# A change to a kernel

A Trainium2 kernel in raw Bass. Each change is traced through the code before it is run; then its result is given, and at the end why.

## The inputs

From the reference program:

~~~python
D_MODEL = 1024
BATCH = 1
SEQ = 512
DEPTH = 2
GLA_HEADS = 4
GLA_DK = 64
GLA_DV = 128
GLA_RANK = 16
GLA_TAU = 16.0
GLA_CHUNK = 64
DIFF_HEADS = 4
DIFF_DH = 64
DIFF_DV = 2 * DIFF_DH
Q_BLOCK = 128
REL_BUCKETS = 32
REL_MAX_DIST = 128
N_GROUPS = 4
EXPERTS_PER_GROUP = 8
N_EXPERTS = N_GROUPS * EXPERTS_PER_GROUP
TOP_K = 2
D_EXPERT = D_MODEL // 2
RMS_EPS = 1e-6
GLA_QK_W = GLA_HEADS * GLA_DK
GLA_V_W = GLA_HEADS * GLA_DV
DIFF_QK_W = DIFF_HEADS * 2 * DIFF_DH
DIFF_V_W = DIFF_HEADS * DIFF_DV
IN_SPLITS = (GLA_QK_W, GLA_QK_W, GLA_V_W, GLA_V_W, GLA_RANK, GLA_RANK,
             DIFF_QK_W, DIFF_QK_W, DIFF_V_W, D_MODEL, D_MODEL)
D_IN = GLA_QK_W * 2 + GLA_V_W * 2 + GLA_RANK * 2 + DIFF_QK_W * 2 + DIFF_V_W + D_MODEL * 2
HEAD_DIM = 64
D_MIX = D_MODEL
N_Q_HEADS = 8
N_KV_HEADS = 2
GQA_GROUP = N_Q_HEADS // N_KV_HEADS
ATTN_W = N_Q_HEADS * HEAD_DIM
KV_W = N_KV_HEADS * HEAD_DIM
N_SG_HEADS = 4
SG_W = N_SG_HEADS * HEAD_DIM
SG_CHUNK = 128
N_CONV_GROUPS = 4
def setup_inputs(seed=0):
    out = dict(first_inputs(seed))
    for name, value in second_inputs(seed + 1).items():
        if name != "x":
            out[name + "_2"] = value
    return out
def setup_inputs(seed=0):
    import zlib
    import numpy as np
    out = dict(_drawn_inputs(seed))
    spreads = {}
    factors = {'gla_b_up': 4.742,
     'gla_norm_g': 3.679,
     'diff_qnorm_g': 7.592,
     'diff_knorm_g': 8.0,
     'diff_lambda': 5.028,
     'diff_subnorm_g': 3.385,
     'b_router_group': 8.0,
     'b_router_expert': 5.876,
     'norm1_g_2': 3.873,
     'q_norm_g_2': 8.0,
     'k_norm_g_2': 8.0,
     'sg_norm_g_2': 8.0,
     'norm2_g_2': 5.01}
    for name, (base, spread) in spreads.items():
        noise = np.random.default_rng([zlib.crc32(name.encode()), seed]).standard_normal(out[name].shape)
        drawn = base * np.exp(spread * noise) if base else spread * noise
        out[name] = __import__('jax').numpy.asarray(drawn.astype(out[name].dtype))
    for name, factor in factors.items():
        out[name] = (out[name] * factor).astype(out[name].dtype)
    return out
~~~

## The kernel

This version passes the check below. Parts that the changes do not touch are left out, as marked.

~~~python
import math
from contextlib import ExitStack
import numpy as np
import concourse.bass as bass
from concourse import mybir
ALU = mybir.AluOpType
ACT = mybir.ActivationFunctionType
F32R = mybir.dt.float32r
F32 = mybir.dt.float32
I32 = mybir.dt.int32
AX_X = mybir.AxisListType.X
P = 128
D = 1024
KD = D // P
SEQ = 512
# ... lines 16 to 21 left out
BUCKETS, HEADS = 32, 4
NEXP, NGRP, EPG = 32, 4, 8
# ... lines 24 to 28 left out
KF = DFF // P
RING = 6
# ... lines 31 to 38 left out
BLOCKS = NEXP + EXTRA
# ... lines 40 to 58 left out
    def __init__(self, sem, per, credit=0):
        self.sem, self.per, self.credit, self.given = sem, per, credit, 0
    def more(self, k=1):
        self.given += k
        return k
    def at(self, step, n):
        return step * self.per + (self.credit + n)
class Tickets:
    def __init__(self, order, done, freed):
        self.index = {name: n for n, (name, *_) in enumerate(order)}
        self.order, self.done, self.freed = order, done, freed
        count, last, self.nth, self.banks, self.priors = {}, {}, {}, {}, {}
# ... lines 71 to 80 left out
    def done_at(self, step, name):
        return self.done.at(step, self.index[name] + 1)
    def by(self, name):
        return self.freed[self.order[self.index[name]][1]]
    def freed_at(self, step, name):
        return self.by(name).at(step, self.nth[name])
# ... lines 87 to 152 left out
def order_b():
# ... lines 154 to 169 left out
    t += [(("wo", m), "V") for m in range(KD)] + [(("n2",), "V"), (("nb", 1), "V")]
# ... lines 171 to 173 left out
    return t
UPS = [(2 * n, 2) for n in range(KF // 2 - 1)] + [(KF - 2, 1), (KF - 1, 1)]
def blocks_b():
    b = [(("in", 1), ("su", 1), 0), (("in", 0), ("q", 3), 1), (("in", 3), ("cx", 1), 2), (("in", 2), ("cb", 1), 0)]
    b += [(("wo", 0), ("wo", 3), 1), (("wo", 1), ("wo", 7), 2)]
# ... lines 179 to 185 stand in the diff
    return {"up": lambda j: 2 * P * UPS[j][1] * KD, "dn": lambda j: KF * P}.get(name[0], lambda j: SLOT)(name[1])
class Ring:
    def __init__(self, blocks):
        self.blocks = blocks
        self.at = {b[0]: n for n, b in enumerate(blocks)}
    def slot(self, name):
        return self.blocks[self.at[name]][2]
    def reader_before(self, name):
# ... lines 194 to 196 left out
        before = [last for _, last, s, _ in self.blocks[:n] if s == self.slot(name)]
        return before[-1] if before else None
    def landed(self, step, name, doubled):
        def upto(last):
            return 16 * sum(2 if b[0][0] in doubled else 1 for b in self.blocks[:last + 1] if b[2] == self.slot(name))
        return step * upto(len(self.blocks)) + upto(self.at[name])
    def reader_last(self, slot):
        return [last for _, last, s, _ in self.blocks if s == slot][-1]
# ... lines 205 to 207 left out
def program(nc, ctx, inp, out):
# ... lines 209 to 213 left out
    xT = sb("xT", [P, KD, SEQ])
    at = nc.sbuf_base
    hT = sb("hT", [P, KD, SEQ])
    h_low = nc.alloc_sbuf_tensor_at("s_h_low", [P, KD, SEQ], F32R, offset=at)
    at = nc.sbuf_base
    ring = sb("ring", [P, RING, SLOT])
    parts = nc.alloc_sbuf_tensor_at("s_parts", [P, RING, SLOT], F32R, offset=at)
    at = nc.sbuf_base
    U = sb("units", [P, 32, 512])
    hid_low = nc.alloc_sbuf_tensor_at("s_hid_low", [P, KF, 512], F32R, offset=at)
    units_high = nc.alloc_sbuf_tensor_at("s_units_high", [P, 6, 512], F32R, offset=at + 26 * 2048)
    T = sb("temps", [P, 4, 512])
    aT = sb("aT", [P, 2, NT, P])
    ident = sb("ident", [P, P])
    ones = sb("ones", [P, P])
# ... lines 229 to 260 left out
    gv = U[:, 4:8]
# ... lines 262 to 267 left out
    dq = U[:, 28:32]
    dk = U[:, 20:24]
    dv = U[:, 0:4]
# ... lines 271 to 273 left out
    mrg = [U[:, 16 + k, :] for k in range(4)] + [U[:, 20, :], U[:, 21, :], T[:, 2, :], T[:, 3, :]]
# ... lines 275 to 309 left out
    squares_1 = [U[:, 22 + k, :] for k in range(4)] + [T[:, k, :] for k in range(4)]
    squares_2 = [U[:, 7 + k, :] for k in range(KD)]
    up_t = U[:, 22:26]
    hid = U[:, 0:22]
    mix = [bq[:, i, :] for i in range(4)] + [su[:, i, :] for i in range(2)] + [cb[:, i, :] for i in range(2)]
# ... lines 315 to 320 stand in the diff
    PB = {"f0": 0, "f1": 44, "f2": 88, "n1": 132, "n2": 140, "qn": 148, "kn": 149, "cw": 150}
    NPB = (88, 68)
    ta, tb = order_a(), order_b()
    def counts(order, who):
        return sum(w == who for _, w, *_ in order)
    def sig(name, per, credit=0):
        return Signal(sem(name), per, credit)
    TA = Tickets(ta, sig("a_tickets_done", len(ta)),
                 {"V": sig("a_freed_by_vector", counts(ta, "V"), 1), "A": sig("a_freed_by_scalar", counts(ta, "A"))})
    TB = Tickets(tb, sig("b_tickets_done", len(tb), len(tb)),
                 {"V": sig("b_freed_by_vector", counts(tb, "V"), KD), "A": sig("b_freed_by_scalar", counts(tb, "A"))})
    RA, RB = Ring(blocks_a()), Ring(blocks_b())
    weights_in_a = [sem(f"a_weights_slot{s}") for s in range(RING)]
# ... lines 334 to 343 left out
    x_squared = sig("a_x_squared", 2 * KD)
# ... lines 345 to 348 left out
    weights_high_a, weights_low_a = sig("a_weights_high", len(SPLIT_A)), sig("a_weights_low", len(SPLIT_A))
# ... lines 350 to 353 left out
    keys_queries_decayed = sig("a_keys_queries_decayed", 8)
    end_keys_made = sig("a_chunk_end_keys", 4)
    head_squared = sig("a_head_squared", 16)
    head_normed = sig("a_head_normed", 16)
    lambda_dots, lambda_exp = sig("a_lambda_dots", 1), sig("a_lambda_exp", 1)
# ... lines 359 to 364 stand in the diff
    selected = sig("a_selected", 1)
    routed, more_blocks = sig("a_routed", 1), sig("a_more_blocks", 1)
    h2_stored = [sig(f"a_h2_stored{u}", 32) for u in range(2)]
    y_loaded = [sig(f"a_y_loaded{u}", 64) for u in range(2)]
    y_summed = sig("a_y_summed", NT)
# ... lines 370 to 406 left out
    def slot_view(s, k, n):
        return ring[:, s, 0:k * n].rearrange("p (k n) -> p k n", k=k)
    def wview(R, name, k, n):
        return slot_view(R.slot(name), k, n)
    def flat(units):
        return units.rearrange("p a s -> p (a s)")
    def tok(t, n=1):
        return slice(t * P, (t + n) * P)
    block = ctx.enter_context(nc.Block())
    @block.sync
    def _(sp):
        def kn(w, c0, n):
            return w.rearrange("(k p) n -> p k n", p=P)[:, :, c0:c0 + n]
        for t in range(NT):
            sp.dma_start(flat(hT[:, 2 * t:2 * t + 2]), inp["x"][0, tok(t), :]).then_inc(x_in[t], 16)
        sp.wait_ge(cells_zero, 1)
        def source_a(name, l):
# ... lines 424 to 426 left out
            if kind == "lr":
                return KD, 32, kn(inp["w_in"][l], C_LR, 32)
            if kind in ("ya", "yb"):
                return 4, D, kn(inp["w_branch_a" if kind == "ya" else "w_branch_b"][l], 0, D)
            if kind == "wo":
                return KD, 512, kn(inp["w_out"][l], 512 * j, 512)
# ... lines 433 to 443 stand in the diff
                if j < 2:
                    sp.dma_start(slot_view(s, 4, D), kn(inp["w_expert_in"][l, e], 0, D)[:, 4 * j:4 * j + 4, :]).then_inc(weights_in_m[s], 16)
                else:
                    sp.dma_start(slot_view(s, 4, D), kn(inp["w_expert_out"][l, e], 0, D)).then_inc(weights_in_m[s], 16)
        with sp.Fori(0, DEPTH) as l:
            settle(sp)
            before = sp.value_load(cells[0:1, 0:1], min_val=0, max_val=BLOCKS)
            for name, *_ in RA.blocks:
                s = RA.slot(name)
                reader = RA.reader_before(name)
                if reader is None:
                    sp.wait_ge(freed_in_m[s % 3].sem, freed_in_m[s % 3].at(before * 2, s // 3 - 1))
                else:
                    sp.wait_ge(TA.done.sem, TA.done_at(l, reader))
                settle(sp)
                if name[0] == "rt":
                    v = slot_view(s, KD, 36)
                    sp.dma_start(v[:, :, 0:4], kn(inp["w_router_group"][l], 0, 4)).then_inc(weights_in_a[s], 16)
                    sp.dma_start(v[:, :, 4:36], kn(inp["w_router_expert"][l], 0, 32)).then_inc(weights_in_a[s], 16)
# ... lines 463 to 470 stand in the diff
            with sp.Fori(0, ahead) as pair:
                for u in range(2):
                    e = sp.value_load(block_expert[0:1, bass.ds(2 * pair + (2 + u), 1)], min_val=0, max_val=NEXP - 1)
                    expert(l, before * 2 + (2 * pair + 2), e, u, False)
        total = sp.value_load(cells[0:1, 0:1], min_val=0, max_val=BLOCKS)
        with sp.Fori(0, DEPTH) as l:
            for name, *_ in RB.blocks:
                s = RB.slot(name)
                reader = RB.reader_before(name)
                if reader is None:
                    sp.wait_ge(freed_in_m[s % 3].sem, freed_in_m[s % 3].at(total * 2, s // 3 - 1))
                    settle(sp)
                    sp.wait_ge(TB.done.sem, l * TB.done.per + (TB.index[RB.reader_last(s)] + 1))
                else:
                    sp.wait_ge(TB.done.sem, TB.done_at(l, reader))
                settle(sp)
                j = name[1]
                if name[0] in ("in", "wo"):
                    src = inp["w_in_2" if name[0] == "in" else "w_out_2"][l]
                    sp.dma_start(slot_view(s, KD, 512), kn(src, 512 * j, 512)).then_inc(weights_in_b[s], 16)
                elif name[0] == "up":
                    i, n = UPS[j]
                    v = slot_view(s, KD, 2 * P * n)
                    for c in range(2):
                        sp.dma_start(v[:, :, P * n * c:P * n * c + P * n], kn(inp["ffn_w_up_2"][l], DFF * c + P * i, P * n)).then_inc(weights_in_b[s], 16)
                else:
                    sp.dma_start(slot_view(s, KF, P), kn(inp["ffn_w_down_2"][l], P * j, P)).then_inc(weights_in_b[s], 16)
        for t in range(NT):
            sp.wait_ge(out_copied, 2 * (t + 1))
            sp.dma_start(out[0, tok(t), :], flat(hT[:, 2 * t:2 * t + 2])).then_inc(out_stored, 16)
        sp.wait_ge(out_stored, 16 * NT)
    @block.gpsimd
    def _(pool):
# ... lines 504 to 510 left out
        pool.dma_start(U[0:BUCKETS, 2, 0:HEADS], inp["rel_bias"]).then_inc(setup_d, 16)
# ... lines 512 to 556 left out
        def rows(src):
            return src.rearrange("(k p) -> k p", p=P)
        def small(signal, dst, src):
            pool.dma_start(dst, src).then_inc(signal.sem, signal.more(16))
        with pool.Fori(0, DEPTH) as l:
            settle(pool)
            before = pool.value_load(cells[0:1, 0:1], min_val=0, max_val=BLOCKS)
# ... lines 564 to 573 left out
            def low_part(n):
                size = KD * 2 * RANK if n == 0 else SLOT
                s = RA.slot(SPLIT_A[n])
                pool.wait_ge(weights_high_a.sem, weights_high_a.at(l, n + 1))
                settle(pool)
                pool.tensor_tensor(parts[:, s, 0:size], ring[:, s, 0:size], parts[:, 4 + n % 2, 0:size].bitcast(F32),
                                   ALU.subtract).then_inc(weights_low_a.sem, weights_low_a.more())
            for n in range(7):
                low_part(n)
            for h in range(HEADS):
                if h >= 2:
                    low_part(5 + h)
                if h < 2:
                    pool.wait_ge(TA.done.sem, TA.done_at(l, ("o", 1, 1)))
                else:
                    pool.wait_ge(TA.by(("L", NT * (h - 1) - 1, 1)).sem, TA.freed_at(l, ("L", NT * (h - 1) - 1, 1)))
                settle(pool)
                row = rel_dram[h, 0:1, P - 1:P - 1 + REL_W]
                small(relm_in[h], relm[h % 2], bass.AP(tensor=row.tensor, offset=row.offset, ap=[[REL_N - 1, P], [1, REL_W]]))
            low_part(9)
            pool.wait_ge(TA.done.sem, TA.done_at(l, ("L", HEADS * NT - 1, 1)))
# ... lines 595 to 601 stand in the diff
                pool.dma_start(h2_rows[tok(t), :], h2t[t % 2]).then_inc(h2_stored[t % 2].sem, h2_stored[t % 2].more(16))
            for u in range(2):
                pool.wait_ge(h2_stored[u].sem, h2_stored[u].at(l, 32))
            pool.wait_ge(routed.sem, routed.at(l, 1))
            settle(pool)
# ... lines 607 to 628 left out
            for u in range(2):
                pool.wait_ge(m_scattered[u], (before + ahead) * 16 + 48)
            for t in range(NT):
                if t >= 2:
                    pool.wait_ge(TA.done.sem, TA.done_at(l, ("yt", 2 * t - 3)))
# ... lines 634 to 636 left out
        with pool.Fori(0, DEPTH) as l:
# ... lines 638 to 648 left out
            def low_part(n):
                s, size = RB.slot(SPLIT_B[n]), size_b(SPLIT_B[n])
                pool.wait_ge(weights_high.sem, weights_high.at(l, n + 1))
                settle(pool)
                pool.tensor_tensor(parts[:, s, 0:size], ring[:, s, 0:size], parts[:, 4 + n % 2, 0:size].bitcast(F32),
                                   ALU.subtract).then_inc(weights_low.sem, weights_low.more())
# ... lines 655 to 668 left out
    def _(pe):
        def mm(o, lhsT, rhs, start, stop):
            return pe.matmul(o, lhsT=lhsT, rhs=rhs, start=start, stop=stop)
# ... lines 672 to 683 left out
        for j in range(8):
            if j % 2 == 0:
                pe.wait_ge(x_in[j // 2], 16)
            rows = flat(hT[:, 2 * (j // 2):2 * (j // 2) + 2])
# ... lines 688 to 699 left out
        pe.wait_ge(setup_a, 1 + HEADS)
        with pe.Fori(0, DEPTH) as l:
            pe.wait_ge(TA.freed["V"].sem, TA.freed["V"].at(l, 0))
            settle(pe)
            before = pe.value_load(cells[0:1, 0:1], min_val=0, max_val=BLOCKS)
            def opened(name):
                prior = TA.prior(name)
                if prior:
                    pe.wait_ge(TA.by(prior).sem, TA.freed_at(l, prior))
                return psum[:, TA.bank(name), :]
            def done(last):
                last.then_inc(TA.done.sem, TA.done.more())
            def fm(name, w, c0, rhs, kn):
                o = opened(name)
                for k in range(kn):
                    last = mm(o, w[:, k, c0:c0 + P], rhs[:, k, :], k == 0, k == kn - 1)
                done(last)
            def block_parts(name):
                n = SPLIT_A.index(name)
                pe.wait_ge(weights_high_a.sem, weights_high_a.at(l, n + 1))
                pe.wait_ge(weights_low_a.sem, weights_low_a.at(l, n + 1))
                return slot_parts(4 + n % 2), slot_parts(RA.slot(name))
            def fm_parts(name, w, c0):
                o = opened(name)
                done(of_parts(o, lambda a, k: w[a][:, k, c0:c0 + P], lambda b, k: h_parts[b][:, k, :]))
# ... lines 725 to 735 stand in the diff
                pe.wait_ge(head_squared.sem, head_squared.at(l, k + 1))
                done(mm(o, m[:], (T if k < 12 else on_temps)[:, k % 2, :], True, True))
            sumsq(("n1",), x_squared, 0)
            def ada(j):
                o = opened(("ada", j))
                pe.wait_ge(weights_in_a[RA.slot(("ada", j))], RA.landed(l, ("ada", j), ("rt",)))
                w = wview(RA, ("ada", j), KD, 512)
                for k in range(KD):
                    for c in range(4):
                        last = mm(o[32 * c:32 * c + 32, 0:P], cact[:, k, 32 - j:64 - j], w[:, k, tok(c)], k == 0, k == KD - 1)
                done(last)
            def turn_ada(half, last):
                o = opened(("adt", half))
# ... lines 749 to 752 left out
            o = opened(("par",))
# ... lines 754 to 762 left out
            for p in range(2):
                for d in range(2):
                    o = opened(("z", d, p))
                    pe.wait_ge(TA.by(("lr",)).sem, TA.freed_at(l, ("lr",)))
# ... lines 767 to 780 left out
            def chunk_kv(p):
                for d in range(2):
                    pe.wait_ge(TA.by(("kt", p, d)).sem, TA.freed_at(l, ("kt", p, d)))
                    pe.wait_ge(TA.by(("gv", 3)).sem, TA.freed_at(l, ("gv", 3)))
                    for j in range(4):
                        o = opened(("kv", p, d, j))
                        for k in kv_chunks(j):
                            n, c = (k if d == 0 else NCH - 1 - k), (k % 4) // 2
                            rows = slice(64 * (n % 2), 64 * (n % 2) + 64)
                            last = mm(o[:, 256 * c:256 * c + 256], kendT[rows, d, n // 2, :], gv[rows, n // 2, 256 * p:256 * p + 256], True, True)
                        done(last)
            def scores(p):
                pe.wait_ge(keys_queries_decayed.sem, keys_queries_decayed.at(l, 4 * p + 4))
                for hh in range(2):
                    rows = slice(64 * hh, 64 * hh + 64)
# ... lines 796 to 802 left out
            def outputs(p):
                for hh in range(2):
                    rows = slice(64 * hh, 64 * hh + 64)
# ... lines 806 to 850 left out
            for i in range(HEADS * NT + 2):
                if i < HEADS * NT:
                    h, t = divmod(i, NT)
                    for c in range(2):
                        rows = slice(64 * c, 64 * c + 64)
                        o = opened(("L", i, c))
                        if i == 0 and c == 0:
                            pe.wait_ge(head_normed.sem, head_normed.at(l, 12))
                        done(mm(o, dq[rows, h, tok(t)], dk[rows, h, :], True, True))
                if i >= 2:
# ... lines 861 to 866 left out
                    else:
                        if m == 0:
                            pe.wait_ge(weights_in_a[RA.slot(("ya",))], RA.landed(l, ("ya",), ("rt",)))
# ... lines 870 to 872 left out
                    for k in range(NT):
                        last = pe.transpose(o[:, tok(k)], pe_[:, j % 2, 0, tok(k)], ident[:])
                    done(last)
                    if j % NT == NT - 1:
                        h = j // NT
                        o = opened(("pv", h))
                        pe.wait_ge(TA.by(("T", j)).sem, TA.freed_at(l, ("T", j)))
                        pe.wait_ge(TA.by(("dv", 3)).sem, TA.freed_at(l, ("dv", 3)))
                        for k in range(NT):
                            last = mm(o, dv[:, k, P * h:P * h + P], wT[:, k, :], k == 0, k == NT - 1)
# ... lines 883 to 886 left out
            for h in range(HEADS):
                if h == 0:
                    w = block_parts(("gb", 0))
                fm_parts(("gb", h), w, P * h)
                head_sumsq(("on", h), 12 + h, ones)
# ... lines 892 to 911 stand in the diff
            pe.wait_ge(h_ready.sem, h_ready.at(l, 2 * KD))
            for t in range(NT):
                for k in range(KD):
                    last = mm(o[:, 36 * t:36 * t + 36], hT[:, k, tok(t)], w[:, k, :], k == 0, k == KD - 1)
            done(last)
            for i in range(2 * NT):
                o = opened(("tm", i))
                for f in range(4):
                    last = pe.transpose(o[:, tok(f)], hT[:, 4 * (i % 2) + f, tok(i // 2)], ident[:])
                done(last)
            o = opened(("pos",))
            pe.wait_ge(selected.sem, selected.at(l, 1))
            for t in range(NT):
                for q in range(t):
                    mm(o[:, NEXP * t:NEXP * t + NEXP], ones[:], selS[:, q, :], q == 0, False)
                mm(o[:, NEXP * t:NEXP * t + NEXP], tri[:], selS[:, t, :], t == 0, True)
            for t in range(NT):
                last = mm(o[:, P:P + NEXP], ones[:], selS[:, t, :], t == 0, t == NT - 1)
# ... lines 930 to 999 left out
        with pe.Fori(0, DEPTH) as l:
            pe.wait_ge(TB.freed["V"].sem, TB.freed["V"].at(l, 0))
            def opened(name):
                prior = TB.prior(name)
                if prior:
                    pe.wait_ge(TB.by(prior).sem, TB.freed_at(l, prior))
                return psum[:, TB.bank(name), :]
            def done(last):
                last.then_inc(TB.done.sem, TB.done.more())
            def block_parts(name):
                n = SPLIT_B.index(name)
                pe.wait_ge(weights_high.sem, weights_high.at(l, n + 1))
                pe.wait_ge(weights_low.sem, weights_low.at(l, n + 1))
                k = KF if name[0] == "dn" else KD
                return tuple(parts[:, s, 0:size_b(name)].rearrange("p (k n) -> p k n", k=k) for s in (4 + n % 2, RB.slot(name)))
# ... lines 1015 to 1097 left out
            for j in range(PAIRS + 3):
                if j < PAIRS:
# ... lines 1100 to 1105 left out
                    for c in range(2):
                        rows = slice(64 * c, 64 * c + 64)
# ... lines 1108 to 1202 left out
    def _(ve):
# ... lines 1204 to 1218 left out
        with ve.Fori(0, DEPTH) as l:
# ... lines 1220 to 1223 left out
            def done(name):
                ve.wait_ge(TA.done.sem, TA.done_at(l, name))
                return psum[:, TA.bank(name), :]
# ... lines 1227 to 1233 left out
            before = ve.value_load(cells[0:1, 0:1], min_val=0, max_val=BLOCKS)
# ... lines 1235 to 1268 left out
            for k in range(KD):
                ve.wait_ge(h_high_a.sem, h_high_a.at(l, k + 1))
                ve.tensor_tensor(h_low[:, k, :], hT[:, k, :], h_hi[:, k, :].bitcast(F32), ALU.subtract).then_inc(h_low_a.sem, h_low_a.more())
# ... lines 1272 to 1291 left out
            def end_keys(p):
                for d in range(2):
                    ve.wait_ge(keys_queries_decayed.sem, keys_queries_decayed.at(l, 4 * p + 2 * d + 1))
                    if p:
                        ve.wait_ge(TA.done.sem, TA.done_at(l, ("kt", 0, d)))
# ... lines 1297 to 1299 left out
            def states(p):
                if p:
                    ve.wait_ge(TA.done.sem, TA.done_at(l, ("o", 0, 1)))
# ... lines 1303 to 1316 left out
            def mask_scores(p):
                for hh in range(2):
                    if p:
                        ve.wait_ge(TA.done.sem, TA.done_at(l, ("o", 0, hh)))
# ... lines 1321 to 1329 left out
            def gla_norm(i):
                rstd(("gn", i), 1 + i, P)
                link(ve.tensor_tensor(raw_o[:, i, :], raw_o[:, i, :], T[:, 2, :], ALU.mult))
                ve.scalar_tensor_tensor(out=oa[:, i, :], in0=raw_o[:, i, :], scalar=par[:, PA["gn"]:PA["gn"] + 1], in1=oa[:, i, :], op0=ALU.mult, op1=ALU.mult).then_inc(head_normed.sem, head_normed.more())
            ve.wait_ge(TA.done.sem, TA.done_at(l, ("gv", 0)))
# ... lines 1335 to 1347 left out
            def head_norm(kind, i, k, w, gain, n=64, temps=T):
                rstd((kind, i), k, n, temps)
                ve.scalar_tensor_tensor(out=w[:, i, :], in0=w[:, i, :], scalar=gain, in1=temps[:, 2, :], op0=ALU.mult, op1=ALU.mult).then_inc(head_normed.sem, head_normed.more())
# ... lines 1351 to 1354 left out
            def gate_a(m):
                o = done(("ya", m))
                ve.wait_ge(gates_made.sem, gates_made.at(l, 1 if m < 4 else 3))
                ve.tensor_tensor(mrg[m], o, mrg[m], ALU.mult).then_inc(TA.by(("ya", m)).sem, TA.by(("ya", m)).more())
            for i in range(HEADS * NT + 2):
                if i < HEADS * NT:
                    h, t = divmod(i, NT)
                    b = i % 2
                    if i >= 2:
                        ve.wait_ge(TA.done.sem, TA.done_at(l, ("T", i - 2)))
# ... lines 1365 to 1373 left out
                if 1 <= i <= HEADS * NT:
# ... lines 1375 to 1381 left out
                if i >= 2 and branch(i)[0] == "ya":
                    gate_a(branch(i)[1])
                if late_ada(i):
                    add_ada(late_ada(i))
            modulation(1, 4, 12)
# ... lines 1387 to 1398 stand in the diff
            for k in range(KD):
                ve.tensor_tensor(hT[:, k, :], xT[:, k, :], T[:, 2, :], ALU.mult).then_inc(h_scaled.sem, h_scaled.more())
            def b4(ap, n):
                return ap.rearrange("p (t c) -> p t c", c=1).to_broadcast([P, NT, n])
            def pr(a, b):
# ... lines 1404 to 1409 left out
            ve.tensor_tensor(lgt, done(("rt",))[:, 0:36 * NT].rearrange("p (t c) -> p t c", t=NT),
                                              rtb[:, None, :].to_broadcast([P, NT, 36]), ALU.add).then_inc(TA.by(("rt",)).sem, TA.by(("rt",)).more())
            ve.wait_ge(TA.by(("rt",)).sem, TA.freed_at(l, ("rt",)))
# ... lines 1413 to 1421 left out
            ve.tensor_tensor(r4[1], gl, b4(q[0], NGRP), ALU.subtract).then_inc(router_diff.sem, router_diff.more())
# ... lines 1423 to 1431 left out
            ve.tensor_tensor(q[5], q[4], q[3], ALU.subtract).then_inc(router_diff.sem, router_diff.more())
# ... lines 1433 to 1441 left out
            first = vals[:, :, 0:NEXP, :]
# ... lines 1443 to 1560 left out
        with ve.Fori(0, DEPTH) as l:
# ... lines 1562 to 1565 left out
            def done(name):
                ve.wait_ge(TB.done.sem, TB.done_at(l, name))
                return psum[:, TB.bank(name), :]
# ... lines 1569 to 1610 left out
            for j in range(PAIRS + 3):
                if j < PAIRS:
                    i, t = divmod(j, NT)
                    b = 2 * (j % 2)
                    ve.wait_ge(TB.done.sem, TB.done_at(l, ("L", j, 1)))
# ... lines 1616 to 1630 left out
                if 2 <= j < PAIRS + 2:
                    i, t = divmod(j - 2, NT)
                    o = done(("T", j - 2, 1))
                    if i and t == 0:
                        ve.wait_ge(TB.done.sem, TB.done_at(l, ("pv", i - 1)))
                    ve.tensor_copy(bwT[1][:, :, tok(t)], o.rearrange("p (k s) -> p k s", k=NT)).then_inc(TB.by(("T", j - 2, 1)).sem, TB.by(("T", j - 2, 1)).more())
# ... lines 1637 to 1669 left out
                for k in MIX_SPLIT.get(j, ()):
                    ve.wait_ge(mix_high.sem, mix_high.at(l, MIX_ORDER.index(k) + 1))
                    ve.tensor_tensor(h_low[:, k, :], mix[k], h_hi[:, k, :].bitcast(F32), ALU.subtract).then_inc(mix_low.sem, mix_low.more())
            for m in range(KD):
                ve.tensor_tensor(xT[:, m, :], done(("wo", m)), xT[:, m, :], ALU.add).then_inc(TB.by(("wo", m)).sem, TB.by(("wo", m)).more())
            norm(1, ("n2",), PB["n2"])
            def low_hidden(k):
                ve.wait_ge(hidden_high.sem, hidden_high.at(l, k + 1))
                ve.tensor_tensor(hid_low[:, k, :], hid[:, k, :], hid_hi[k].bitcast(F32), ALU.subtract).then_inc(hidden_low.sem, hidden_low.more())
# ... lines 1679 to 1694 left out
            for m in range(KD):
                ve.tensor_tensor(xT[:, m, :], done(("dn", m)), xT[:, m, :], ALU.add).then_inc(TB.by(("dn", m)).sem, TB.by(("dn", m)).more())
        for j in range(8):
            ve.wait_ge(out_turned, j + 1)
            ve.tensor_copy(flat(hT[:, 2 * (j // 2):2 * (j // 2) + 2])[:, 512 * (j % 2):512 * (j % 2) + 512], psum[:, j, :]).then_inc(out_copied, 1)
    @block.scalar
    def _(ae):
        def copy(o, i, scale=None):
            return ae.activation(o, i, ACT.Copy) if scale is None else ae.activation(o, i, ACT.Copy, scale=scale)
# ... lines 1704 to 1707 left out
        for h in range(HEADS):
            ae.wait_ge(setup_p, 10 + h)
            copy(U[:, 8 + 2 * h:10 + 2 * h], psum[:, 2 * h:2 * h + 2, :]).then_inc(setup_a, 1)
        with ae.Fori(0, DEPTH) as l:
            settle(ae)
            before = ae.value_load(cells[0:1, 0:1], min_val=0, max_val=BLOCKS)
# ... lines 1714 to 1723 stand in the diff
            def scale_shift(first, sh):
                for k in range(KD):
                    ae.wait_ge(h_scaled.sem, h_scaled.at(l, first + k + 1))
                    ae.activation(hT[:, k, :], hT[:, k, :], ACT.Identity, bias=mod[:, sh + k:sh + k + 1], scale=s1[:, first + k:first + k + 1]).then_inc(h_ready.sem, h_ready.more())
            def high_part(n):
                size = KD * 2 * RANK if n == 0 else SLOT
                s = RA.slot(SPLIT_A[n])
                ae.wait_ge(weights_in_a[s], RA.landed(l, SPLIT_A[n], ("rt",)))
                last = {name: last for name, last, *_ in RA.blocks}[SPLIT_A[n - 2]] if n >= 2 else ("ada", 1 + n)
                ae.wait_ge(TA.done.sem, TA.done_at(l, last))
                copy(parts[:, 4 + n % 2, 0:size], ring[:, s, 0:size]).then_inc(weights_high_a.sem, weights_high_a.more())
            def head_norms(names, first, raw, temps=T):
                for n in range(len(names) + 1):
                    if n < len(names):
                        k = first + n
                        if k >= 2:
                            ae.wait_ge(TA.done.sem, TA.done_at(l, norms[k - 2]))
                        ae.activation(temps[:, k % 2, :], raw[n], ACT.Square).then_inc(head_squared.sem, head_squared.more())
# ... lines 1742 to 1753 left out
            for k in range(KD):
                ae.wait_ge(h_ready.sem, h_ready.at(l, k + 1))
                copy(h_hi[:, k, :], hT[:, k, :]).then_inc(h_high_a.sem, h_high_a.more())
            copy(T[0:2 * RANK, 3, :], done(("lr",))[0:2 * RANK, :]).then_inc(TA.by(("lr",)).sem, TA.by(("lr",)).more())
# ... lines 1758 to 1763 left out
            for n, name in enumerate((("gk", 0), ("gk", 1), ("gq", 0), ("gq", 1))):
                o = done(name)
                copy((gk + gq)[n], o, 0.125 if n >= 2 else None).then_inc(TA.by(name).sem, TA.by(name).more())
# ... lines 1767 to 1775 left out
            for t in range(NT):
                copy(gv[:, t, :], done(("gv", t))).then_inc(TA.by(("gv", t)).sem, TA.by(("gv", t)).more())
            def copy_kt(p):
                for d in range(2):
                    o = done(("kt", p, d))
                    if p:
                        ae.wait_ge(TA.done.sem, TA.done_at(l, ("kv", 0, d, 3)))
                    copy(kendT[:, d, :, :], o.rearrange("p (t f) -> p t f", t=NT)).then_inc(TA.by(("kt", p, d)).sem, TA.by(("kt", p, d)).more())
            def silu_gg(i):
                ae.activation(oa[:, i, :], done(("gg", i)), ACT.Silu).then_inc(TA.by(("gg", i)).sem, TA.by(("gg", i)).more())
            def copy_o(p):
                for hh in range(2):
                    copy(raw_o[:, 2 * p + hh, :], done(("o", p, hh))).then_inc(TA.by(("o", p, hh)).sem, TA.by(("o", p, hh)).more())
            def copy_dq(i):
                copy(dq[:, i, :], done(("dq", i))).then_inc(TA.by(("dq", i)).sem, TA.by(("dq", i)).more())
# ... lines 1791 to 1806 left out
            for i in range(4):
                copy(dk[:, i, :], done(("dk", i))).then_inc(TA.by(("dk", i)).sem, TA.by(("dk", i)).more())
            ae.wait_ge(TA.by(("dk", 3)).sem, TA.freed_at(l, ("dk", 3)))
            head_norms(norms[8:12], 8, [dk[:, i, :] for i in range(4)])
            ae.wait_ge(head_normed.sem, head_normed.at(l, 4))
            high_part(7)
            for t in range(NT):
                copy(dv[:, t, :], done(("dv", t))).then_inc(TA.by(("dv", t)).sem, TA.by(("dv", t)).more())
            for i in range(HEADS * NT + 2):
# ... lines 1816 to 1821 left out
                if i >= 2 and branch(i)[0] == "ga":
                    m = branch(i)[1]
                    copy(mrg[m], done(("ga", m))).then_inc(TA.by(("ga", m)).sem, TA.by(("ga", m)).more())
                if i >= 2:
                    j = i - 2
                    o = done(("T", j))
                    if j >= NT:
                        ae.wait_ge(TA.done.sem, TA.done_at(l, ("pv", j // NT - 1)))
                    copy(wT[:, :, tok(j % NT)], o.rearrange("p (k s) -> p k s", k=NT)).then_inc(TA.by(("T", j)).sem, TA.by(("T", j)).more())
                    if j % NT == NT - 1:
                        copy(dq[:, j // NT, :], done(("pv", j // NT))).then_inc(TA.by(("pv", j // NT)).sem, TA.by(("pv", j // NT)).more())
                if i == 5:
                    ae.wait_ge(TA.by(("ga", 3)).sem, TA.freed_at(l, ("ga", 3)))
                    ae.activation(U[:, 16:20], U[:, 16:20], ACT.Sigmoid).then_inc(gates_made.sem, gates_made.more())
                if i == 7:
                    high_part(8)
                if i == 13:
                    ae.wait_ge(TA.by(("ga", 7)).sem, TA.freed_at(l, ("ga", 7)))
                    for gates in (U[:, 20:22], T[:, 2:4]):
                        ae.activation(gates, gates, ACT.Sigmoid).then_inc(gates_made.sem, gates_made.more())
                if i == 15:
                    high_part(9)
            ae.wait_ge(TA.by(("pv", 3)).sem, TA.freed_at(l, ("pv", 3)))
# ... lines 1845 to 1853 stand in the diff
            W = U[:, 23, 164:512]
            ae.activation(W[:, 16:32], W[:, 16:32], ACT.Exp).then_inc(router_exp.sem, router_exp.more())
            ae.wait_ge(router_diff.sem, router_diff.at(l, 2))
            ae.activation(W[:, 228:232], W[:, 228:232], ACT.Exp).then_inc(router_exp.sem, router_exp.more())
            for i in range(2 * NT):
# ... lines 1859 to 1861 left out
                copy(h2t[(i // 2) % 2][:, 512 * (i % 2):512 * (i % 2) + 512], o).then_inc(TA.by(("tm", i)).sem, TA.by(("tm", i)).more())
# ... lines 1863 to 1865 left out
            def copy_x(number, u):
                ae.wait_ge(m_x_turned.sem, m_x_turned.at(number, u + 1))
                ae.wait_ge(m_in_read[1].sem, m_in_read[1].at(number, u - 1))
                copy(xsT[u % 2][:, :, :], psum[:, 2, :].rearrange("p (k s) -> p k s", k=4)).then_inc(m_xsT_copied.sem, m_xsT_copied.more())
# ... lines 1870 to 1888 left out
        with ae.Fori(0, DEPTH) as l:
            def done(name):
                ae.wait_ge(TB.done.sem, TB.done_at(l, name))
                return psum[:, TB.bank(name), :]
# ... lines 1893 to 1895 left out
            def squares(place, ready):
                for k in range(KD):
                    ready(k)
                    ae.activation(place[k], xT[:, k, :], ACT.Square).then_inc(x_squared_b.sem, x_squared_b.more())
            def high_part(n):
                s, size = RB.slot(SPLIT_B[n]), size_b(SPLIT_B[n])
                ae.wait_ge(weights_in_b[s], RB.landed(l, SPLIT_B[n], ("up",)))
                last = {name: last for name, last, *_ in RB.blocks}[SPLIT_B[n - 2]]
                if n >= 2:
                    ae.wait_ge(TB.done.sem, TB.done_at(l, last))
                else:
                    ae.wait_ge(TB.done.sem, l * TB.done.per + (TB.index[last] + 1))
                copy(parts[:, 4 + n % 2, 0:size], ring[:, s, 0:size]).then_inc(weights_high.sem, weights_high.more())
            def h_high_part(which):
                for k in range(KD):
# ... lines 1911 to 1914 left out
                    copy(h_hi[:, k, :], hT[:, k, :]).then_inc(h_high_b.sem, h_high_b.more())
            def take(name, place, scale=None):
                copy(place, done(name), scale).then_inc(TB.by(name).sem, TB.by(name).more())
            def take_head(x):
                name = ("kk",) if x == 0 else ("q", x - 1)
                o = done(name)
                if x >= 2:
                    ae.wait_ge(TB.done.sem, TB.done_at(l, ("ss", x - 2)))
                ae.activation(T[:, x % 2, :], o, ACT.Square).then_inc(head_squared_b.sem, head_squared_b.more())
# ... lines 1924 to 1930 left out
            squares(squares_1, lambda k: ae.wait_ge(TB.freed["V"].sem, TB.freed["V"].at(l, k + 1 - KD)))
# ... lines 1932 to 1952 left out
            for j in range(PAIRS + 3):
                if j < PAIRS:
# ... lines 1955 to 1957 left out
                    for c in range(2):
                        if j >= 2:
                            ae.wait_ge(TB.done.sem, TB.done_at(l, ("T", j - 2, c)))
# ... lines 1961 to 1969 left out
                if 2 <= j < PAIRS + 2:
                    i, t = divmod(j - 2, NT)
                    o = done(("T", j - 2, 0))
                    if i and t == 0:
                        ae.wait_ge(TB.done.sem, TB.done_at(l, ("pv", i - 1)))
# ... lines 1975 to 2002 left out
                ae.wait_ge(TB.by(("wo", k)).sem, TB.freed_at(l, ("wo", k)))
# ... lines 2004 to 2060 left out
~~~

## The check

Each version is built for the chip and then run in the instruction-level simulator with its race detector on. The run must end, and the outputs must be finite and agree with the reference within bounds. A version can fail by a data race, a semaphore race, a deadlock, NaN or inf, wrong values, a read of memory that it has not written, or a refusal by the build. The simulator fills memory that was never written with NaN and refuses most reads of bytes that still belong to an earlier tile.

## Change 1, to the kernel above

~~~diff
--- before.py
+++ after.py
@@ -179,7 +179,8 @@
     b += [(("up", n), ("uv", i + c - 1), n % 3) for n, (i, c) in enumerate(UPS)]
     b += [(("dn", m), ("dn", m), s) for m, s in enumerate((0, 1, 2, 0, 1, 2, 1, 2))]
     return [(name, last, s, None) for name, last, s in b]
-SPLIT_A = [("lr",), ("gqk",), ("gv",), ("gg",), ("dq",), ("dk",), ("dv",), ("ga", 0), ("ga", 1), ("gb", 0), ("gb", 1)]
+SPLIT_A = [("lr",), ("gqk",), ("gv",), ("gg",), ("dq",), ("dk",), ("dv",), ("ga", 0), ("ga", 1), ("gb", 0), ("gb", 1), ("yb",), ("wo", 0),
+           ("wo", 1)]
 SPLIT_B = [name for name, *_ in blocks_b()]
 TERMS = ((0, 0), (1, 0), (0, 1))
 def size_b(name):
@@ -315,6 +316,8 @@
     h_hi = parts[:, 3, :].rearrange("p (k s) -> p k s", k=KD)
     h_parts = (h_hi, h_low)
     mix_parts = h_parts
+    dq_hi = [hid_low[:, 8 + k, :] for k in range(HEADS)]
+    dq_low = [units_high[:, 2 + k, :] for k in range(HEADS)]
     hid_hi = [units_high[:, k, :] for k in range(6)] + [h_low[:, k, :] for k in range(KD)] + [h_hi[:, k, :] for k in range(KD)]
     PA = {"b_ada": 0, "n1": 48, "n2": 56, "bup": 64, "gn": 68, "sub": 69, "qn": 70, "kn": 71}
     NPA = 72
@@ -359,6 +362,8 @@
     max_negated = sig("a_negated_max", HEADS * NT)
     exps_made = sig("a_exps", 2 * HEADS * NT)
     weights_made = sig("a_attention_weights", HEADS * NT)
+    dq_high, dq_lowered = sig("a_attention_high", HEADS), sig("a_attention_low", HEADS)
+    merged_high, merged_low = sig("a_merged_high", KD), sig("a_merged_low", KD)
     gates_made = sig("a_branch_a_gates", 3)
     relm_in = [sig(f"a_relm_in{h}", 16) for h in range(HEADS)]
     router_exp, router_diff = sig("a_router_exp", 2), sig("a_router_diff", 2)
@@ -433,11 +438,12 @@
             c = {"gqk": 0, "gv": C_GV, "gg": C_GG, "dq": C_DQ, "dk": C_DK, "dv": C_DV, "ga": C_GA, "gb": C_GB}[kind]
             return KD, 512, kn(inp["w_in"][l], c + 512 * j, 512)
         freed_in_m = (m_in_read[0], m_in_read[1], m_down_made)
-        def expert(l, number, e, u, layer_first):
-            for j in range(3):
+        last_of_high = {3: ("wo", 7), 4: ("wo", 3), 5: ("wo", 7)}
+        def expert(l, number, e, u, layer_first, pieces=range(3)):
+            for j in pieces:
                 s = 3 * u + j
                 if layer_first:
-                    sp.wait_ge(TA.done.sem, TA.done_at(l, RA.reader_last(s) if s < 3 else ("gb", 7)))
+                    sp.wait_ge(TA.done.sem, TA.done_at(l, RA.reader_last(s) if s < 3 else last_of_high[s]))
                     settle(sp)
                 sp.wait_ge(freed_in_m[j].sem, freed_in_m[j].at(number, u - 1))
                 settle(sp)
@@ -463,8 +469,8 @@
                 else:
                     k, n, src = source_a(name, l)
                     sp.dma_start(slot_view(s, k, n), src).then_inc(weights_in_a[s], 16)
-            for u in (1, 0):
-                expert(l, before * 2, u, u, True)
+            for u, pieces in ((0, (1,)), (1, (1,)), (1, (0, 2)), (0, (2, 0))):
+                expert(l, before * 2, u, u, True, pieces)
             sp.wait_ge(routed.sem, routed.at(l, 1))
             settle(sp)
             ahead = sp.value_load(cells[0:1, 1:2], min_val=NEXP // 2 - 1, max_val=BLOCKS // 2 - 1)
@@ -595,7 +601,8 @@
             settle(pool)
             small(router_bias_in, rtb[:, 0:4], inp["b_router_group"][l].partition_broadcast(P))
             small(router_bias_in, rtb[:, 4:36], inp["b_router_expert"][l].partition_broadcast(P))
-            low_part(10)
+            for n in range(10, len(SPLIT_A)):
+                low_part(n)
             for t in range(NT):
                 pool.wait_ge(TA.by(("tm", 2 * t + 1)).sem, TA.freed_at(l, ("tm", 2 * t + 1)))
                 settle(pool)
@@ -725,11 +732,11 @@
             def tm_parts(name, w, t):
                 o = opened(name)
                 done(of_parts(o, lambda a, k: h_parts[a][:, k, tok(t)], lambda b, k: w[b][:, k, :]))
-            def sumsq(name, signal, first):
+            def sumsq(name, signal, first, rows=hT):
                 o = opened(name)
                 for k in range(KD):
                     pe.wait_ge(signal.sem, signal.at(l, first + k + 1))
-                    last = mm(o, ones[:], hT[:, k, :], k == 0, k == KD - 1)
+                    last = mm(o, ones[:], rows[:, k, :], k == 0, k == KD - 1)
                 done(last)
             def head_sumsq(name, k, m):
                 o = opened(name)
@@ -892,20 +899,28 @@
             w = block_parts(("gb", 1))
             for m in range(4, 8):
                 fm_parts(("gb", m), w, P * (m % 4))
-            pe.wait_ge(weights_in_a[RA.slot(("yb",))], RA.landed(l, ("yb",), ("rt",)))
-            pe.wait_ge(head_normed.sem, head_normed.at(l, 16))
+            w = [x.rearrange("p k n -> p (k n)").rearrange("p (k n) -> p k n", k=4) for x in block_parts(("yb",))]
+            pe.wait_ge(dq_high.sem, dq_high.at(l, HEADS))
+            pe.wait_ge(dq_lowered.sem, dq_lowered.at(l, HEADS))
             for m in range(8):
-                fm(("yb", m), slot_view(RA.slot(("yb",)), 4, D), P * m, dq, 4)
+                o = opened(("yb", m))
+                for n, (a, rows) in enumerate(((0, dq_hi), (1, dq_hi), (0, dq_low))):
+                    for k in range(HEADS):
+                        last = mm(o, w[a][:, k, tok(m)], rows[k], n == 0 and k == 0, n == 2 and k == HEADS - 1)
+                done(last)
             for m in range(KD):
                 if m % 4 == 0:
-                    pe.wait_ge(weights_in_a[RA.slot(("wo", m // 4))], RA.landed(l, ("wo", m // 4), ("rt",)))
-                if m == 0:
-                    pe.wait_ge(TA.by(("yb", 7)).sem, TA.freed_at(l, ("yb", 7)))
+                    w = block_parts(("wo", m // 4))
                 o = opened(("wo", m))
-                for k in range(KD):
-                    last = mm(o, wview(RA, ("wo", m // 4), KD, 512)[:, k, tok(m % 4)], mrg[k], k == 0, k == KD - 1)
+                for n, (a, b) in enumerate(TERMS):
+                    for k in range(KD):
+                        if m == 0 and n == 0:
+                            pe.wait_ge(merged_high.sem, merged_high.at(l, k + 1))
+                        if m == 0 and n == 2:
+                            pe.wait_ge(merged_low.sem, merged_low.at(l, k + 1))
+                        last = mm(o, w[a][:, k, tok(m % 4)], h_parts[b][:, k, :], n == 0 and k == 0, n == 2 and k == KD - 1)
                 done(last)
-            sumsq(("n2",), x_squared, KD)
+            sumsq(("n2",), x_squared, KD, U)
             o = opened(("rt",))
             pe.wait_ge(weights_in_a[RA.slot(("rt",))], RA.landed(l, ("rt",), ("rt",)))
             w = wview(RA, ("rt",), KD, 36)
@@ -1387,12 +1402,21 @@
             link(ve.scalar_tensor_tensor(out=s1[:, 8:16], in0=mod[:, 32:40], scalar=1.0, in1=par[:, 56:64], op0=ALU.add, op1=ALU.mult))
             for h in range(HEADS):
                 head_norm("on", h, 13 + h, dq, sc[:, 6:7], P, on_temps)
+            for h in range(HEADS):
+                ve.wait_ge(dq_high.sem, dq_high.at(l, h + 1))
+                ve.tensor_tensor(dq_low[h], dq[:, h, :], dq_hi[h].bitcast(F32), ALU.subtract).then_inc(dq_lowered.sem, dq_lowered.more())
+            def low_merged(m):
+                ve.wait_ge(merged_high.sem, merged_high.at(l, m + 1))
+                ve.tensor_tensor(h_low[:, m, :], mrg[m], h_hi[:, m, :].bitcast(F32), ALU.subtract).then_inc(merged_low.sem, merged_low.more())
             for m in range(8):
                 o = done(("yb", m))
                 ve.wait_ge(TA.by(("gb", m)).sem, TA.freed_at(l, ("gb", m)))
                 link(ve.tensor_tensor(T[:, m % 2, :], o, gate_b[m], ALU.mult))
                 ve.wait_ge(TA.by(("ya", m)).sem, TA.freed_at(l, ("ya", m)))
                 ve.tensor_tensor(mrg[m], mrg[m], T[:, m % 2, :], ALU.add).then_inc(TA.by(("yb", m)).sem, TA.by(("yb", m)).more())
+                if m:
+                    low_merged(m - 1)
+            low_merged(7)
             for m in range(KD):
                 ve.scalar_tensor_tensor(out=xT[:, m, :], in0=done(("wo", m)), scalar=mod[:, 16 + m:17 + m], in1=xT[:, m, :], op0=ALU.mult, op1=ALU.add).then_inc(TA.by(("wo", m)).sem, TA.by(("wo", m)).more())
             rstd(("n2",), 17, D)
@@ -1714,10 +1738,10 @@
             def done(name):
                 ae.wait_ge(TA.done.sem, TA.done_at(l, name))
                 return psum[:, TA.bank(name), :]
-            def squares(first, ready):
+            def squares(first, ready, rows=hT):
                 for k in range(KD):
                     ready(k)
-                    ae.activation(hT[:, k, :], xT[:, k, :], ACT.Square).then_inc(x_squared.sem, x_squared.more())
+                    ae.activation(rows[:, k, :], xT[:, k, :], ACT.Square).then_inc(x_squared.sem, x_squared.more())
             def take_root(name, k, temps=T):
                 ae.wait_ge(TA.by(name).sem, TA.freed_at(l, name))
                 ae.activation(temps[:, 3, :], temps[:, 2, :], ACT.Sqrt).then_inc(root_taken.sem, root_taken.more())
@@ -1845,9 +1869,19 @@
             ae.wait_ge(TA.done.sem, TA.done_at(l, ("adt", 1)))
             head_norms(norms[12:16], 12, [dq[:, i, :] for i in range(4)], on_temps)
             high_part(10)
+            for h in range(HEADS):
+                ae.wait_ge(head_normed.sem, head_normed.at(l, 13 + h))
+                copy(dq_hi[h], dq[:, h, :]).then_inc(dq_high.sem, dq_high.more())
             for m in range(8):
+                if m == 4:
+                    high_part(11)
                 ae.activation(gate_b[m], done(("gb", m)), ACT.Sigmoid).then_inc(TA.by(("gb", m)).sem, TA.by(("gb", m)).more())
-            squares(KD, lambda k: ae.wait_ge(TA.by(("wo", k)).sem, TA.freed_at(l, ("wo", k))))
+            high_part(12)
+            for m in range(8):
+                ae.wait_ge(TA.by(("yb", m)).sem, TA.freed_at(l, ("yb", m)))
+                copy(h_hi[:, m, :], mrg[m]).then_inc(merged_high.sem, merged_high.more())
+            high_part(13)
+            squares(KD, lambda k: ae.wait_ge(TA.by(("wo", k)).sem, TA.freed_at(l, ("wo", k))), U)
             take_root(("n2",), 17)
             scale_shift(KD, 24)
             ae.wait_ge(router_diff.sem, router_diff.at(l, 1))
~~~

### Trace

1. The diff, hunk by hunk.
- `SPLIT_A` grows from 11 to 14 names: yb n=11, wo0 n=12, wo1 n=13.
- `dq_hi` is `hid_low[8..11]`. `dq_low` is `units_high[2..5]`.
- Four new signals: `dq_high`, `dq_lowered` (4 per layer), `merged_high`, `merged_low` (8 per layer).
- `expert` takes `pieces`, and slots 3, 4, 5 wait for wo7, wo3, wo7.
- First expert loads now go in slot order 1, 4, 3, 5, 2, 0.
- Pool runs `low_part` 10 to 13.
- PE `sumsq` takes `rows`. yb and wo become three-term products, and n2 reads `U`.
- Vector adds four dq subtractions and eight `low_merged`.
- Scalar adds dq copies, `high_part` 11, 12, 13 and merged copies. The n2 squares go to `U[0:8]`.

2. Aliases. `parts` starts at the address of `ring`, so `h_hi` is slot 3 and the high halves are slots 4 and 5. `h_low` starts at the address of `hT`. `hid_low[8..11]` is U units 8 to 11. `units_high` starts at unit 26, so `dq_low[h]` is unit 28+h, the same bytes as `dq[:, h, :]`. No SBUF is added.

3. Signal totals. Scalar issues `high_part` 10, 11, 12, 13 after the earlier ten, and Pool issues `low_part` 0 to 6, 7, 8, 9, then 10 to 13. Both reach 14, the new `len(SPLIT_A)`. `dq_high` gets 4 and `merged_high` 8. `merged_low` gets m=0..6 inside the loop and 7 after it. The counts match.

4. Is a high buffer overwritten early? n=11 writes slot 5, last holding n=9 (gb0); `last` is gb3. n=12 writes slot 4, held by gb1, and waits for gb7. n=13 writes slot 5 again and waits for yb7. The last matmul of each reader carries the increment. The Trainium skill's TensorE page states that matmuls start and complete in program order, so earlier reads of the buffer are over. Pool's read is over too, because `block_parts` waited for the low count.

5. Can slots 0 to 2 be wrong for yb, wo0 or wo1? `blocks_a` is left out. The old `expert` let slots 3 to 5 be overwritten after gb7, before yb and wo ran, so in the passing code yb, wo and rt lie in slots 0 to 2. The in-place low part therefore cannot hit the high slots. The exact rotation is unseen.

6. Could `high_part(11)` at m=4 hang? Scalar has done sigmoids 0 to 3, then waits for yb landed and gb3. gb3 needs nothing from the blocked sigmoids 4 to 7. The landing waits for the prior reader of yb's slot. With gb0 and gb1 loaded just before, a three-slot rotation leaves the slot of ya, whose readers finish in the attention loop. Only a yb placed in gb1's slot could wait for gb7, and no printed line shows that. This stays open but unlikely.

7. The dq split. Scalar waits `head_normed` 13+h, then copies unit 28+h to unit 8+h. `head_norm("on", h)` increments to exactly 13+h. Vector waits `dq_high` h+1 before subtracting in place. PE waits 4 and 4 before yb0. Do the copies block Vector's four norms? `head_norms` has already taken all four roots on Scalar, so Vector finishes by itself. Units 8 to 11 are outside dv, gv, mrg, dk and dq; `gate_b`, `on_temps` and `pe_` are defined in lines left out.

8. yb shapes. `slot_parts` is [P, 8, 512]; flattened and split by four it gives 4 by 1024, the layout the load wrote by `slot_view(s, 4, D)`. `w[a][:, k, tok(7)]` ends at column 1024. The group has 12 matmuls, start on the first and stop on the last, each 512 columns, one bank. The products are hi·hi, low·hi, hi·low.

9. Merging. For m=0 Vector waits done yb0, adds, and frees yb0; Scalar copies mrg[0] into `h_hi[0]`. For m=1 Vector frees yb1, then `low_merged(0)` waits `merged_high` 1. For m=7 it does `low_merged(6)`, then 7 waits count 8. Scalar never waits for `merged_low`, so no cycle appears. Is gb still reading `h_low` or `h_hi` then? Done yb0 lies behind gb7 on PE, and Scalar's copy lies behind Vector's free of yb0. That closes both overwrites.

10. Do `high_part(12)` and `(13)` hold the merge? n=12 precedes the copies and waits for gb7 and wo0 landed; it needs no freed yb. n=13 follows copy 7 and waits yb7 done. PE wo0 to wo3 need high 13 and low 13, which stand before that. `block_parts(("wo", 1))` is taken at m=4 only. Pool proceeds in the same order.

11. wo operands. At m=0 each k in the first term waits `merged_high` k+1, and the third term waits `merged_low` k+1. The second term reuses `h_hi`. Later m inherit these waits on the PE queue. The removed wait on yb7 freed is covered by `merged_high` 8, which Scalar gives only after it.

12. Squares in `U[0:8]`. Units 0 to 7 held dv and gv, whose readers are before wo on PE. Vector's yb-loop reads come before its free of wo k, which Scalar awaits. PE waits `x_squared` KD+k+1 and reads `U[:, k, :]`. The move leaves `h_low` intact for wo7 while the squares begin. The next write to `hT` by Vector follows n2 done, which lies after wo7. `rstd` writes T[2], which is mrg[6]; Vector waited `merged_high` 8, so Scalar's read is over.

13. Expert loads. Slot 4 is last read by wo0, closed by wo3. Slot 5 holds wo1's high half, closed by wo7. Slot 3 is `h_hi`, also wo7. Slots 0 to 2 keep `reader_last`. No further RA load stands behind these waits, so SP cannot starve PE. Each slot still receives one load on its own semaphore, so the order change leaves counts alone.

14. Values. A high part plus remainder with three products drops only low·low; the same form already feeds gq, dq and the gates. Its change in the router's inputs should be small, though top-2 near ties leave some risk.

15. The riskiest access is the overwrite of `h_low` and `h_hi` with the merged halves, closed by done yb0 behind gb7. Unseen placement of yb's slot and of units 8 to 11 remains the residual risk. The printed lines show no failure, so a pass is expected.

Verdict before the run: it passes the check (chance of passing: 82 in 100).

### Result

The version passed the check. It also gave the right result on a Trainium2 chip.

## Why change 1 passed

A near version read memory that it had not written, or went out of bounds:

~~~text
RuntimeError: Attempt to read data for sbuf tensor s_h_low_49 (id: 8) accessed memory that's potentially conflicting with
  - s_hT (line 211, 
~~~

From that version to this one:

~~~diff
--- before.py
+++ after.py
@@ -733,9 +733,9 @@
                 o = opened(name)
                 done(of_parts(o, lambda a, k: h_parts[a][:, k, tok(t)], lambda b, k: w[b][:, k, :]))
-            def sumsq(name, signal, first):
+            def sumsq(name, signal, first, rows=hT):
                 o = opened(name)
                 for k in range(KD):
                     pe.wait_ge(signal.sem, signal.at(l, first + k + 1))
-                    last = mm(o, ones[:], hT[:, k, :], k == 0, k == KD - 1)
+                    last = mm(o, ones[:], rows[:, k, :], k == 0, k == KD - 1)
                 done(last)
             def head_sumsq(name, k, m):
@@ -921,5 +921,5 @@
                         last = mm(o, w[a][:, k, tok(m % 4)], h_parts[b][:, k, :], n == 0 and k == 0, n == 2 and k == KD - 1)
                 done(last)
-            sumsq(("n2",), x_squared, KD)
+            sumsq(("n2",), x_squared, KD, U)
             o = opened(("rt",))
             pe.wait_ge(weights_in_a[RA.slot(("rt",))], RA.landed(l, ("rt",), ("rt",)))
@@ -1739,8 +1739,8 @@
                 ae.wait_ge(TA.done.sem, TA.done_at(l, name))
                 return psum[:, TA.bank(name), :]
-            def squares(first, ready):
+            def squares(first, ready, rows=hT):
                 for k in range(KD):
                     ready(k)
-                    ae.activation(hT[:, k, :], xT[:, k, :], ACT.Square).then_inc(x_squared.sem, x_squared.more())
+                    ae.activation(rows[:, k, :], xT[:, k, :], ACT.Square).then_inc(x_squared.sem, x_squared.more())
             def take_root(name, k, temps=T):
                 ae.wait_ge(TA.by(name).sem, TA.freed_at(l, name))
@@ -1882,5 +1882,5 @@
                 copy(h_hi[:, m, :], mrg[m]).then_inc(merged_high.sem, merged_high.more())
             high_part(13)
-            squares(KD, lambda k: ae.wait_ge(TA.by(("wo", k)).sem, TA.freed_at(l, ("wo", k))))
+            squares(KD, lambda k: ae.wait_ge(TA.by(("wo", k)).sem, TA.freed_at(l, ("wo", k))), U)
             take_root(("n2",), 17)
             scale_shift(KD, 24)
~~~

The easiest place to break was the second norm's squares. `h_low` is allocated at the offset of `hT`, so both names cover the same bytes. After this change every `("wo", m)` group reads `h_parts[b][:, k, :]`, whose low half is `h_low`, in its third term. Scalar's `squares` waits only for `TA.freed_at(l, ("wo", k))`. Square 0 may therefore run once wo0 is freed, while wo1 to wo7 still need all eight low slices.

The near version wrote those squares into `hT[:, k, :]`. Its run stopped on a read of `s_h_low` that conflicts with `s_hT`. The message names no instruction pair; likely it is a wo matmul's read after a square's write.

This version passes `U` to both `squares` and `sumsq`, so the squares land in units 0 to 7, where PE reads them. Those units held `dv` and `gv`, whose PE readers precede wo. `hT` is next written after `rstd(("n2",), 17, D)`, whose PE sum stands behind wo7. The old kernel could write `hT` there because its wo read `mrg[k]`.

The rule is the code's aliasing plus the message: bytes still to be read under one name must not be written under the other.

The trace in hindsight. Step 12 decided it: the move to `U` "leaves `h_low` intact for wo7 while the squares begin", which is exactly what the near run lacked. Step 15 ranked the merged-half overwrite as riskier; that access is closed by done yb0 behind gb7. Steps 5 and 6 rested on the left-out `blocks_a`, and step 7 on the left-out definitions of `gate_b`, `on_temps` and `pe_`. The pass settles for the simulator that `high_part(11)` does not hang and that units 8 to 11 are free. The chip's right result supports the values that step 14 doubted.

To carry over. When a matmul's operand moves into a buffer that shares bytes with another name, check every later writer of that other name, here a per-block square released after the first output block, against the last matmul that still reads the operand.
